# A change to a kernel

A Trainium2 kernel in Tile. Each change is traced through the code before it is run; then its result is given, and at the end why.

## The inputs

From the reference program:

~~~python
D_MODEL = 1024
BATCH = 1
SEQ = 512
DEPTH = 2
GRID_W = 64
NA_HEADS = 8
NA_HEAD_DIM = 64
NA_WIDTH = NA_HEADS * NA_HEAD_DIM
NA_ROWS = 8
NA_COLS = 16
Q_BLOCK_COLS = 16
KEY_BAND_COLS = Q_BLOCK_COLS + NA_COLS
N_COL_BLOCKS = GRID_W // Q_BLOCK_COLS
F_GROUPS = 4
F_GROUP_DIM = 128
F_WIDTH = F_GROUPS * F_GROUP_DIM
IN_COLS = 3 * NA_WIDTH + F_WIDTH + 2 * D_MODEL
D_FF = 2816
RMS_EPS = 1e-6
kernel_name = "hybrid_na_fnet_macaron_encoder"
_drawn_inputs = setup_inputs
def setup_inputs(seed: int = 0) -> dict:
    key = jax.random.key(seed)
    ks = jax.random.split(key, 20)
    L, D, F = DEPTH, D_MODEL, D_FF
    def w(k, shape, fan_in, mult=1.0):
        return jax.random.normal(k, shape, jnp.float32) * (mult * fan_in ** -0.5)
    def gain(k, shape):
        return 1.0 + 0.05 * jax.random.normal(k, shape, jnp.float32)
    return {
        "x": jax.random.normal(ks[0], (BATCH, SEQ, D), jnp.float32),
        "ffn1_norm": gain(ks[1], (L, D)),
        "ffn1_w_in": w(ks[2], (L, D, 2 * F), D),
        "ffn1_w_out": w(ks[3], (L, F, D), F),
        "mix_norm": gain(ks[4], (L, D)),
        "mix_w_in": w(ks[5], (L, D, IN_COLS), D),
        "mix_gate_bias": 0.1 * jax.random.normal(ks[6], (L, 2, D), jnp.float32),
        "na_rpb": 0.5 * jax.random.normal(ks[7], (L, NA_HEADS, 2 * NA_ROWS - 1, 2 * NA_COLS - 1), jnp.float32),
        "na_w_out": w(ks[8], (L, NA_WIDTH, D), NA_WIDTH),
        "f_w_out": w(ks[9], (L, F_WIDTH, D), F_WIDTH),
        "mix_w_o": w(ks[10], (L, D, D), D),
        "ffn2_norm": gain(ks[11], (L, D)),
        "ffn2_w_in": w(ks[12], (L, D, 2 * F), D),
        "ffn2_w_out": w(ks[13], (L, F, D), F),
        "final_norm": gain(ks[14], (D,)),
    }
def setup_inputs(seed=0):
    import zlib
    import numpy as np
    out = dict(_drawn_inputs(seed))
    spreads = {}
    factors = {'mix_gate_bias': 2.792}
    for name, (base, spread) in spreads.items():
        noise = np.random.default_rng([zlib.crc32(name.encode()), seed]).standard_normal(out[name].shape)
        drawn = base * np.exp(spread * noise) if base else spread * noise
        out[name] = __import__('jax').numpy.asarray(drawn.astype(out[name].dtype))
    for name, factor in factors.items():
        out[name] = (out[name] * factor).astype(out[name].dtype)
    return out
~~~

## The kernel

This version passes the check below. Parts that the changes do not touch are left out, as marked.

~~~python
from contextlib import ExitStack, nullcontext
import numpy as np
import concourse.bass as bass
import concourse.tile as tile
from concourse import mybir
from concourse._compat import with_exitstack
F32 = mybir.dt.float32
F32R = mybir.dt.float32r
BF16 = mybir.dt.bfloat16
I32 = mybir.dt.int32
AF = mybir.ActivationFunctionType
ALU = mybir.AluOpType
AX = mybir.AxisListType
P = 128
D = 1024
T = 512
L = 2
DT = D // P
TB = T // P
# ... lines 20 to 26 left out
AHEAD = 2
# ... lines 28 to 33 left out
def _granules():
    names, at = [], {}
    def put(*key):
        at[key] = len(names)
        names.append(key)
# ... lines 39 to 77 left out
):
    nc = tc.nc
    V, S, G, PE = nc.vector, nc.scalar, nc.gpsimd, nc.tensor
# ... lines 81 to 83 left out
    wp = ctx.enter_context(tc.tile_pool(name="wp", bufs=1))
    kp = ctx.enter_context(tc.tile_pool(name="kp", bufs=1))
    pp = ctx.enter_context(tc.tile_pool(name="pp", bufs=8, space=bass.MemoryType.PSUM))
# ... lines 87 to 91 left out
    def slot(dt=F32, s="k", shape=(4, 256)):
        return kp.tile([P, *shape], dt, tag="k", name=nm(s), bufs=23)
    def hilo(s):
        t = slot(F32R, s, (2, T))
        return t[:, 0, :], t[:, 1, :]
    def bank(s="ps"):
        return pp.tile([P, T], F32, tag="ps", name=nm(s))
    def pair(s="ps"):
        return [bank(s), bank(s)]
    x = cp.tile([P, TB, D], F32, tag="x", name="x")
# ... lines 102 to 106 left out
    warm = slot(BF16, "warm", (T,))
    V.memset(warm, 0.0)
    S.activation(warm[:, 0:1], ones, AF.Tanh)
# ... lines 110 to 112 left out
    class Raw:
        def __init__(self, key, n=1024, plus=None):
            self.key, self.n, self.plus, self.t = key, n, plus, None
        def load(self, parts=1):
            if self.t is None:
# ... lines 118 to 123 left out
    class Item:
# ... lines 125 to 135 left out
        def prep(self, nxt):
            n = self.raw.n
            hi = wp.tile([P, 1024], F32R, tag="whi", name=nm("whi"), bufs=3)[:, 0:n]
# ... lines 139 to 141 left out
            if self.neg:
                S.activation(hi, t, AF.Copy, scale=-1.0)
                self.last = V.scalar_tensor_tensor(lo, t, -1.0, hi.bitcast(F32), ALU.mult, ALU.subtract)
            else:
                for c in range(0, n, n // self.parts):
                    cs = slice(c, c + n // self.parts)
                    S.activation(hi[:, cs], t[:, cs], AF.Copy)
                    if nxt:
                        nxt.summed()
                    self.last = V.tensor_tensor(lo[:, cs], t[:, cs], hi[:, cs].bitcast(F32), ALU.subtract)
# ... lines 152 to 154 left out
    def stage_items():
        items, st = [], 0
        def add(*a, **k):
            items.append(Item(*a, stage=st, **k))
# ... lines 159 to 216 left out
    class Stream:
# ... lines 218 to 222 left out
        def fetch(self, to):
            n = len(self.items)
            while self.loaded < min(to, n) and self.items[self.loaded].stage <= self.stage:
                self.items[self.loaded].load()
                self.loaded += 1
        def prep(self, to):
            n = len(self.items)
            while self.prepped < min(to, n) and self.items[self.prepped].stage <= self.stage:
                self.fetch(self.prepped + self.depth)
                ahead = self.items[self.prepped + 1 : min(self.prepped + 2, self.loaded)]
                self.items[self.prepped].prep(ahead[0] if ahead else None)
# ... lines 234 to 239 left out
        def next(self, ahead=AHEAD):
            self.prep(self.pos + 1 + ahead)
            it = self.items[self.pos]
            self.pos += 1
            return it.out
    ws = Stream()
    raw_pool = [None]
    def mm3(ps, lh, ll, rh, rl, start, stop, again=False):
        PE.matmul(ps, lh, rh, start=start, stop=False, skip_group_check=again)
        PE.matmul(ps, lh, rl, start=False, stop=False, skip_group_check=again)
        PE.matmul(ps, ll, rh, start=False, stop=stop, skip_group_check=again)
    def split(hi, lo, src, scale=None):
        if scale is None:
            S.activation(hi, src, AF.Copy)
            V.tensor_tensor(lo, src, hi.bitcast(F32), ALU.subtract)
            return
        S.activation(hi, src, AF.Copy, scale=scale)
        V.scalar_tensor_tensor(lo, src, scale, hi.bitcast(F32), ALU.mult, ALU.subtract)
# ... lines 258 to 268 left out
    class Norm:
# ... lines 270 to 278 left out
        def squares(self, i, j, bs=(0, 1)):
            for tb in [2 * j + b for b in bs]:
                junk = sp.tile([P, T], BF16, tag="junk", name=nm("junk"), bufs=2)
                k = 4 * i + tb
                S.activation(junk, x[:, tb, i * T : (i + 1) * T], AF.Square, accum_out=self.ssq[:, k : k + 1])
        def tiles(self, i):
            if self.h[i] is None:
                self.h[i] = np_.tile([P, 4, T], F32R, tag="xh", name=nm("xh"), bufs=2)
                self.l[i] = np_.tile([P, 4, T], F32R, tag="xl", name=nm("xl"), bufs=2)
        def given(self, i, k, src):
            self.tiles(i)
            g = self.gain(4 * i + k)
            split(self.h[i][:, k, :], self.l[i][:, k, :], src, g)
            for j in range(2):
                if (i, j) not in self.raw:
                    self.raw[i, j] = slot(F32, "xr")
                V.tensor_scalar(self.raw[i, j][:, k, :], src[:, j * 256 : (j + 1) * 256], g, None, ALU.mult)
        def later(self, *quads):
            self.due += quads
        def settle(self):
            while self.due:
                self.quad(*self.due.pop(0))
        def quad(self, i, j):
            self.quad_high(i, j)()
        def quad_high(self, i, j):
# ... lines 304 to 306 left out
            raw = self.raw[i, j] = slot(F32, "xr")
            for k2 in range(2):
# ... lines 309 to 313 left out
                for k in range(2):
                    kt = 2 * k2 + k
                    S.activation(raw[:, kt, :], tr[:, k, :], AF.Copy, scale=self.gain(4 * i + kt))
            S.activation(hq, raw, AF.Copy)
            return lambda: V.tensor_tensor(lq, raw, hq.bitcast(F32), ALU.subtract)
# ... lines 319 to 321 left out
        def terms(self, tb):
            e, f = small("e", 1), small("ef", 1)
            V.tensor_scalar(e, self.ssq[:, tb : tb + 1], 1.0 / D, EPS, ALU.mult, ALU.add)
            V.tensor_scalar(f, e, -0.5, None, ALU.mult)
            return e, f
        def inverse(self, tb, e, f):
            b = self.ssq[:, 4 + tb : 5 + tb]
            q, mh, r, t = small("sq", 1), small("mh", 1), small("inv", 1), small("rt", 1)
            self.inv[tb] = r
            S.activation(q, b, AF.Sqrt, scale=1.0 / D, bias=e)
            yield
            V.tensor_scalar(mh, b, -0.5 / D, f, ALU.mult, ALU.add)
            V.reciprocal(r, q)
            yield
            V.tensor_scalar(t, r, r, mh, ALU.mult, ALU.mult)
            V.tensor_scalar(r, t, 1.5, r, ALU.add, ALU.mult)
            yield
        def inverses(self, a):
# ... lines 340 to 343 left out
            yield
            V.tensor_scalar(ms, ms, 1.0 / D, EPS, ALU.mult, ALU.add)
            S.activation(q, ms, AF.Sqrt)
            yield
            V.reciprocal(r, q)
            yield
            V.tensor_tensor(t, r, r, ALU.mult)
            yield
            V.scalar_tensor_tensor(t, t, -0.5, ms, ALU.mult, ALU.mult)
            yield
            V.scalar_tensor_tensor(r, t, 1.5, r, ALU.add, ALU.mult)
            yield
# ... lines 356 to 364 left out
        def rstd_steps(self):
# ... lines 366 to 369 left out
            S.activation(q, ms, AF.Sqrt)
            yield
# ... lines 372 to 375 left out
            yield
# ... lines 377 to 381 left out
        def spread(self, R):
# ... lines 383 to 385 left out
            src = bass.AP(tensor=row.tensor, offset=row.offset, ap=[[0, P], [1, T]])
            G.dma_start(out=R, in_=src)
    def late_low(parts, again=False):
        for ps, lh, ll, rh, _, start, _ in parts:
            PE.matmul(ps, lh, rh, start=start, stop=False, skip_group_check=again)
            PE.matmul(ps, ll, rh, start=False, stop=False, skip_group_check=again)
        for ps, lh, _, _, rl, _, stop in parts:
            PE.matmul(ps, lh, rl, start=False, stop=stop, skip_group_check=again)
    def product(ps, acts, kts, start, stop=True, again=False, hook=None, by_block=False, ahead=AHEAD):
        h, l, off = acts
        n = (len(kts) + 1) // 2
        def granule(i, w, b):
            res = []
            for k, kt in enumerate(kts[2 * i : 2 * i + 2]):
                c, z = slice(off + b * P, off + (b + 1) * P), slice(k * T, (k + 1) * T)
                res.append((
# ... lines 402 to 405 left out
        if by_block:
            w = [ws.next() for _ in range(n)]
# ... lines 408 to 411 left out
        for i in range(n):
            w = ws.next(AHEAD if i < n - 1 else ahead)
# ... lines 414 to 420 left out
    def product_T(ps, acts, start):
        h, l, off = acts
        c = slice(off, off + 256)
        wh, wl = ws.next()
        for part in range(2):
            for m in range(2):
                to = ps[:, m * 256 : (m + 1) * 256]
                for k in range(4):
                    z = slice(k * 256 + m * P, k * 256 + (m + 1) * P)
                    if part:
                        PE.matmul(to, wl[:, z], h[:, k, c], start=False, stop=k == 3, skip_group_check=True)
                    else:
                        one = start and m == 0 and k == 0
                        PE.matmul(to, wh[:, z], h[:, k, c], start=one, stop=False, skip_group_check=True)
                        PE.matmul(to, wh[:, z], l[:, k, c], start=False, stop=False, skip_group_check=True)
# ... lines 436 to 438 left out
    def parts(src, s):
        h, l = slot(F32R, s + "h"), slot(F32R, s + "l")
        split(h, l, src)
        return h, l, 0
    K4 = list(range(4))
    def snap(ps):
        t = slot(F32, "sn", (2, T))
        for b in range(2):
            S.activation(t[:, b, :], ps[b], AF.Copy)
        return t
    def less(ps, t):
        for b in range(2):
            res = V.tensor_tensor(t[:, b, :], ps[b], t[:, b, :], ALU.subtract)
        return res
    def combos(norm, t4):
# ... lines 454 to 459 left out
        def combine(m):
            p, a, b, op = {
                5: ((0, 0), (0, 0), (0, 1), ALU.subtract),
                7: ((0, 1), (0, 1), (1, 1), ALU.subtract),
                6: ((0, 0), (1, 1), (0, 0), ALU.add),
                4: ((1, 0), (1, 0), (0, 0), ALU.subtract),
            }[m]
            V.tensor_tensor(raw[p], raw[a], raw[b], op)
            yield
            if m != 4 or not t4:
                acts[m] = (slot(F32R, f"t{m}h"), slot(F32R, f"t{m}l"), 0)
            h, l, _ = acts[m]
            S.activation(h, raw[p], AF.Copy)
            yield
            V.tensor_tensor(l, raw[p], h.bitcast(F32), ALU.subtract)
            yield
        return acts, combine
    def stage_ffn(norm, nxt, late):
        hx, lx = norm.h, norm.l
        at = {}
        def at_tile(h, j, c):
            if (h, j, c) not in at:
                at[h, j, c] = slot(F32, "at")
            return at[h, j, c]
        def to_at(a, j, f0, n):
            for q in range(0, n, 2):
# ... lines 486 to 491 left out
                if places[1] == (h, c, i + 1):
                    S.activation(at_tile(h, j, c)[:, i : i + 2, :], tr, AF.Copy)
                else:
                    for k, (h, c, i) in enumerate(places):
                        S.activation(at_tile(h, j, c)[:, i, :], tr[:, k, :], AF.Copy)
# ... lines 497 to 500 left out
        def plain(kt, w, kk, js):
            wh, wl = w
            c = slice(kk * T, (kk + 1) * T)
            i, k = divmod(kt, 4)
            parts = []
            for j in js:
                for b in range(2):
                    t = slice((2 * j + b) * P, (2 * j + b + 1) * P)
                    parts.append((pcl[j][b], hx[i][:, k, t], lx[i][:, k, t], wh[:, c], wl[:, c], kt == 0, kt == DT - 1))
# ... lines 510 to 514 left out
        if first:
            for g in range(2):
                w = ws.next()
                for kk in range(2):
                    plain(2 * g + kk, w, kk, (0, 1))
            w2 = [ws.next(), ws.next()]
# ... lines 521 to 524 left out
            with tc.manual_schedule(engines={mybir.EngineType.DVE, mybir.EngineType.Activation}):
                b11, b12, b21, b22 = raw[0, 0], raw[0, 1], raw[1, 0], raw[1, 1]
                V.tensor_tensor(b11, b11, b12, ALU.subtract)
                V.tensor_tensor(b12, b12, b22, ALU.subtract)
# ... lines 529 to 533 left out
                V.tensor_tensor(b21, b21, b22, ALU.subtract)
                acts[6] = parts(b22, "t2")
                ws.prep(ws.pos + 3)
# ... lines 537 to 540 left out
        def plain_out():
            for j in range(2):
                th = slot(F32, "th", (2, 256))
                for b in range(2):
                    c = 2 * j + b
                    S.activation(th[:, b, :], pcl[j][b][:, 0:256], AF.Tanh, scale=norm.rh[:, c : c + 1])
# ... lines 547 to 551 left out
                late_at.append((th, j, 0, 2))
        def settle_at():
            while late_at:
                to_at(*late_at.pop(0))
        def gate(g, j):
            th = slot(F32, "th", (2, T))
            for b in range(2):
                c = 2 * j + b
                S.activation(th[:, b, :], g[:, b, :], AF.Tanh, scale=norm.rh[:, c : c + 1])
# ... lines 561 to 568 left out
        def hl(src, c, s):
            n = len(CHUNK[0][c])
            h, l = slot(F32R, s + "h"), slot(F32R, s + "l")
            split(h[:, 0:n, :], l[:, 0:n, :], src)
# ... lines 573 to 576 left out
        def update(ps, i, j, sign, bs=(0, 1)):
# ... lines 578 to 581 left out
        for c in range(3):
            steps.append((1, c, lambda c=c: part(0, 0, c)))
        for c in range(3):
            steps.append((2, c, lambda c=c: part(1, 0, c)))
        for c in range(3):
            steps.append((5, c, lambda c=c: comb(part(0, 0, c), part(0, 0, c), part(0, 1, c), ALU.subtract)))
            steps.append((6, c, lambda c=c: comb(part(0, 0, c), part(0, 0, c), part(1, 1, c), ALU.add)))
            steps.append((7, c, lambda c=c: comb(part(0, 1, c), part(0, 1, c), part(1, 1, c), ALU.subtract)))
            steps.append((3, c, lambda c=c: part(1, 1, c)))
        for c in range(3):
            steps.append((4, c, lambda c=c: comb(part(1, 0, c), part(1, 0, c), part(0, 0, c), ALU.subtract)))
# ... lines 593 to 610 left out
        def half_gate(g, j):
            r = R[:, j * 256 : (j + 1) * 256].unsqueeze(1).to_broadcast([P, 2, 256])
            th = slot(F32, "th", (2, 256))
            V.tensor_tensor(g, g, r, ALU.mult)
            S.activation(th, g, AF.Tanh, scale=0.5)
            V.scalar_tensor_tensor(g, th, 1.0, g, ALU.add, ALU.mult)
            return r
        def half_times(g, r, u, to, j):
            V.tensor_tensor(to, u, r, ALU.mult)
            V.tensor_tensor(at_tile(0, j, 0)[:, 0:2, :], g, to, ALU.mult)
        def first_block():
            f0 = 2
            def snap_T(ps):
                t = slot(F32, "sn", (2, 256))
                S.activation(t, ps.rearrange("p (m t) -> p m t", m=2), AF.Copy)
                return t
            def less_T(ps, t):
                V.tensor_tensor(t, ps.rearrange("p (m t) -> p m t", m=2), t, ALU.subtract)
# ... lines 629 to 632 left out
            if len(norm.due) == 2:
                norm.quad(*norm.due.pop(0))
# ... lines 635 to 639 left out
            sb = snap(pb)
# ... lines 641 to 660 left out
            less(pa, sb)
# ... lines 662 to 666 left out
            times(z2, [sb[:, 0, :], sb[:, 1, :]], 1)
# ... lines 668 to 675 left out
            late_at.extend([(z2, 1, f0, 4), (z1, 0, f0, 4)])
        if not first:
            R = slot(F32, "R", (2, T))[:, 0, :]
            first_block()
        for jb in range(0 if first else 1, NB):
            f0 = 2 + 4 * jb
            if first and jb == 0:
                with tc.manual_schedule(engines={mybir.EngineType.DVE, mybir.EngineType.Activation}):
# ... lines 684 to 692 left out
                    sb = snap(pb)
                    norm.rstd()
            else:
                pa, pb, s1, sb = two(jb)
# ... lines 697 to 706 left out
            less(pa, sb)
# ... lines 708 to 710 left out
            times(z2, [sb[:, 0, :], sb[:, 1, :]], 1)
# ... lines 712 to 717 left out
        if late or nxt.mix:
            tc.keep_in_program_order(S.activation(small("sq", 1), ones, AF.Sqrt))
        ps = {}
        for i, (m, c, _) in enumerate(steps):
# ... lines 722 to 727 left out
            if m == 4 and c == 0 and nxt.mix:
                make(i + 2)
                ws.finish_stage()
                swap_pools(1)
            product(
                ps[key], made.pop(i), list(range(len(CHUNK[0][c]))), c == 0 and m in (1, 2, 3, 5, 7), c == 2,
# ... lines 734 to 750 left out
            if m == 4 and c == 0 and late:
                gf[0] = slot(F32, "gf", (D,))
# ... lines 753 to 774 left out
            elif late:
                with (
                    tc.issue_after(ws.items[-1].last.ins),
                    tc.manual_schedule(engines={mybir.EngineType.DVE, mybir.EngineType.Activation}),
                ):
                    ready = nxt.inverses(2)
                    next(ready)
                    gained(2, 0)
                    next(ready)
# ... lines 784 to 786 left out
                    scaled(nxt, 2)
                    update(ps[7], 1, 0, 1, (0,))
                    nxt.squares(1, 0, (0,))
                    root = [nxt.inverse(b, *nxt.terms(b)) for b in range(2)]
                    next(root[0])
                    gained(3, 0)
                    gained(3, 1)
                    scaled(nxt, 3)
                    update(ps[7], 1, 0, 1, (1,))
                    nxt.squares(1, 0, (1,))
                    next(root[1])
                    next(root[0])
                    gained(0, 0)
                    next(root[0])
                    gained(0, 1)
                    scaled(nxt, 0)
                    next(root[1])
                    next(root[1])
# ... lines 805 to 813 left out
    def half(tb, i=None):
        c = slice(0, D) if i is None else slice(i * T, (i + 1) * T)
        return ob[tb][:, c], x[:, tb, c], gf[0][:, c], out[:, tb, c]
    def gained(tb, i):
        if tb not in ob:
            ob[tb] = slot(F32, "o", (D,))
        o_, v, g, _ = half(tb, i)
        V.tensor_tensor(o_, v, g, ALU.mult)
    def scaled(norm, tb):
        o_, _, _, to = half(tb)
        S.activation(o_, o_, AF.Copy, scale=norm.inv[tb])
        nc.sync.dma_start(out=to, in_=o_)
    def whole(norm, tb, i):
        if tb not in ob:
            ob[tb] = slot(F32, "o", (D,))
        o_, v, g, to = half(tb, i)
        V.scalar_tensor_tensor(o_, v, norm.inv[tb], g, ALU.mult, ALU.mult)
        nc.sync.dma_start(out=to, in_=o_)
    def stage_mixer(l, norm, nxt):
# ... lines 833 to 842 left out
        def constants():
            for _ in range(2):
                dfs.append(hilo("dft"))
            rt = slot(F32, "rot", (2, T))
            for hl in range(2):
                for c in range(2):
                    tc.keep_in_program_order(G.dma_start(out=dfs[c][hl], in_=dft[hl, c]))
                src = bass.AP(tensor=rot.tensor, offset=rot.offset + hl * T, ap=[[0, P], [1, T]])
                rots.append(rt[:, hl, :])
                tc.keep_in_program_order(G.dma_start(out=rots[hl], in_=src))
        def proj_T(scale, ahead=AHEAD):
            ps = bank()
            wh, wl = ws.next(ahead)
            for kt in range(DT):
                c = slice(kt * P, (kt + 1) * P)
                mm3(ps, wh[:, c], wl[:, c], *xs[kt], kt == 0, kt == DT - 1)
            def out():
                t = tmp(s="q")
                V.tensor_tensor(t, ps, R, ALU.mult)
                hi, lo = hilo("q")
                if scale is None:
                    S.activation(hi, t, AF.Copy)
                else:
                    S.activation(hi, t, AF.Copy, scale=scale)
                def rest():
                    if scale is None:
                        V.tensor_tensor(lo, t, hi.bitcast(F32), ALU.subtract)
                    else:
                        V.scalar_tensor_tensor(lo, t, scale, hi.bitcast(F32), ALU.mult, ALU.subtract)
# ... lines 872 to 877 stand in the diff
            steps = {m: combine(m) for m in (5, 6, 7, 4)}
            def step(m, n=1):
                for _ in range(n):
                    next(steps[m])
            step(5)
            def t1():
                step(5, 2)
                norm.squares(1, 0)
            pa = pair("A")
            product(pa, acts[1], K4, True, hook=t1)
            root = norm.rstd_steps()
            next(root)
            ws.items[ws.prepped + 1].summed()
            next(root)
            norm.spread(R)
            ws.prep(ws.pos + 3)
            low10 = norm.quad_high(*norm.due.pop(0))
            s1 = snap(pa)
            norm.low01()
            step(6, 2)
            pb = pair("B")
            product(pb, acts[5], K4, True, hook=low10)
            sb = snap(pb)
            S.activation(small("sq", 1), ones, AF.Exp)
            step(6)
            q0 = proj_T(DH**-0.5)
            step(7, 2)
# ... lines 905 to 909 left out
            step(4)
            pc = pair("C")
            product(pc, acts[2], K4, True)
            q[0] = q0()
            q1 = proj_T(DH**-0.5)
            k0 = k0()
            less(pc, s1)
            k[0] = k0()
            product(pb, acts[3], K4, False, again=True)
            q1 = q1()
            less(pb, s2)
            uh, ul = slot(F32R, "uh", (2, T)), slot(F32R, "ul", (2, T))
            S.activation(uh, s2, AF.Copy)
            q[1] = q1()
            norm.flip()
            product(pa, acts[7], K4, False, again=True, hook=lambda: V.tensor_tensor(ul, s2, uh.bitcast(F32), ALU.subtract))
            constants()
            S.activation(mir, mirror, AF.Copy)
            flipped = []
            for c in range(2):
                pm = bank()
                PE.matmul(pm, mir, uh[:, 1 - c, :], start=True, stop=False)
                PE.matmul(pm, mir, ul[:, 1 - c, :], start=False, stop=True)
                t = tmp(s="uf")
                S.activation(t, pm, AF.Copy, scale=norm.rflip[:, c : c + 1])
                flipped.append(t)
            less(pa, sb)
# ... lines 937 to 942 stand in the diff
                    hi, lo = hilo("u")
                    S.activation(hi, w, AF.Copy)
                    us[c].append((hi, lo))
                    rest.append((lo, w, hi))
# ... lines 947 to 955 stand in the diff
            for par in range(2):
                cs = slice(par * 256, (par + 1) * 256)
                for c in range(2):
                    uh, ul = u[c][par]
                    dh, dl = dfs[c]
                    mm3(ps[:, cs], uh[:, gs], ul[:, gs], dh[:, cs], dl[:, cs], c == 0, c == 1)
            return ps
        def rotated(ps, hook=None):
            m1, m2, b_ = tmp(s="m1"), tmp(s="m2"), tmp(s="bt")
            V.tensor_tensor(m1, ps, rots[0], ALU.mult)
            V.tensor_tensor(m2, ps, rots[1], ALU.mult)
            if hook:
                hook()
            V.tensor_tensor(b_[:, 0:256], m1[:, 0:256], m2[:, 256:512], ALU.add)
            V.tensor_tensor(b_[:, 256:512], m1[:, 256:512], m2[:, 0:256], ALU.subtract)
            return b_
        def high_of(t, s):
            hi, lo = hilo(s)
            S.activation(hi, t, AF.Copy)
            def low_of():
                V.tensor_tensor(lo, t, hi.bitcast(F32), ALU.subtract)
                return hi, lo
            return low_of
        def four_ch(b):
            bh, bl = b
            p1, p2 = bank(), bank()
            mm3(p1[:, 0:258], ch[:, 0, 0, :], ch[:, 0, 1, :], bh[:, 0:258], bl[:, 0:258], True, True)
            mm3(p2[:, 0:256], ch[:, 1, 0, :], ch[:, 1, 1, :], bh[:, 256:512], bl[:, 256:512], True, True)
            return p1, p2
        def four_q(p2):
            qs = tmp(s="fq")
            V.memset(qs[:, 0:1], 0.0)
            S.activation(qs[:, 1:256], p2[:, 1:256], AF.Copy)
            return qs
        def four_y(p1, qs):
            y = tmp(s="fy")
            V.tensor_tensor(y[:, 0:256], p1[:, 0:256], qs[:, 0:256], ALU.subtract)
# ... lines 993 to 995 left out
        def four_high(y):
            hi, lo = hilo("y")
            yv = y.rearrange("p (r b c) -> p b r c", r=8, b=8)
            hv = hi.rearrange("p (b r c) -> p b r c", b=8, r=8)
            S.activation(hv, yv, AF.Copy)
            def low_of():
                V.tensor_tensor(lo.rearrange("p (b r c) -> p b r c", b=8, r=8), yv, hv.bitcast(F32), ALU.subtract)
# ... lines 1003 to 1005 left out
        def bias_for(hp):
            bms[hp] = []
            for e in range(2):
                res = mp.tile([P, 3, 256], F32, tag="bm", name=nm("bm"), bufs=4)
                nc.sync.dma_start(out=res, in_=bias_in[(l * NH + 2 * hp + e)])
                bms[hp].append(res)
        def att_scores(i):
            hp, pr = divmod(i, 2)
            (qh, ql), (kh, kl) = q[hp], k[hp]
            ps = [bank(), bank()]
            for jj in range(2):
                j = 2 * pr + jj
                ks = slice(BAND[j] * 64, BAND[j] * 64 + 256)
                qs = slice(j * P, (j + 1) * P)
                for i, (a, b) in enumerate(((qh, kh), (qh, kl), (ql, kh))):
                    for e in range(2):
                        r = slice(64 * e, 64 * e + 64)
                        PE.matmul(
                            ps[e][:, jj * 256 : (jj + 1) * 256], a[r, qs], b[r, ks], start=i == 0, stop=i == 2
                        )
            return ps
        class Probs:
# ... lines 1028 to 1032 left out
            def maxes(self, e):
                hp, pr = divmod(self.i, 2)
                for jj in range(2):
                    c, z = slice(jj * 256, (jj + 1) * 256), 2 * e + jj
                    V.tensor_tensor_reduce(
                        self.s[e][:, c], self.ps[e][:, c], bms[hp][e][:, pr + jj, :], -1.0, -NEG, ALU.add, ALU.min,
                        self.nmx[:, z : z + 1],
                    )
            def exps(self, e):
                for jj in range(2):
                    c, z = slice(jj * 256, (jj + 1) * 256), 2 * e + jj
                    t = self.s[e][:, c]
                    S.activation(t, t, AF.Exp, scale=-1.0, bias=self.nmx[:, z : z + 1], accum_out=self.sm[:, z : z + 1])
            def inverse(self, e):
                V.reciprocal(self.rs[:, 2 * e : 2 * e + 2], self.sm[:, 2 * e : 2 * e + 2])
            def scaled(self, e):
                for jj in range(2):
                    c, z = slice(jj * 256, (jj + 1) * 256), 2 * e + jj
                    S.activation(self.s[e][:, c], self.s[e][:, c], AF.Copy, scale=self.rs[:, z : z + 1])
        def att_probs(i, ps):
            p_ = Probs(i, ps)
            for e in range(2):
                p_.maxes(e)
            for e in range(2):
                p_.exps(e)
                p_.inverse(e)
            for e in range(2):
                p_.scaled(e)
            return p_.s
        def transposed(s_):
            res = []
            for jj in range(2):
                pt = bank()
                for e in range(2):
                    for c in range(2):
                        PE.transpose(
                            pt[:, (2 * c + e) * P : (2 * c + e + 1) * P],
                            s_[e][:, jj * 256 + c * P : jj * 256 + (c + 1) * P], ident,
                        )
                res.append(pt)
            return res
        def att_trans(s_):
            res = []
            for pt in transposed(s_):
                hi, lo = hilo("p")
                with tc.high_priority():
# ... lines 1079 to 1085 stand in the diff
            for jj in range(2):
                ph, pl = p_[jj]
                for c in range(2):
# ... lines 1089 to 1094 stand in the diff
                r = slice(64 * e, 64 * e + 64)
                split(oh[r], ol[r], pv[r, :, e, :])
# ... lines 1097 to 1103 stand in the diff
                    pt_[i] = att_trans(sc.pop(i))
            if hp < 4:
                ps = [att_scores(i) for i in (2 * hp, 2 * hp + 1)]
                for i, p in zip((2 * hp, 2 * hp + 1), ps):
                    sc[i] = att_probs(i, p)
        def rows_of(src, tb, w, kts=range(4), ps=None):
            ps = bank() if ps is None else ps
            t = slice(tb * P, (tb + 1) * P)
            for kt in kts:
                h_, l_ = src[kt]
                wh, wl = w[kt // 2]
                c = slice((kt % 2) * T, (kt % 2 + 1) * T)
# ... lines 1116 to 1125 stand in the diff
                        two = [rows_of(src, b, w, (0, 1, 2)) for b in range(2)]
                ps = rows_of(src, tb, w, (3,), two[tb]) if ahead and tb < 2 else rows_of(src, tb, w)
                S.activation(to[i, tb // 2][:, tb % 2, :], ps, AF.Copy)
                yield
        def gate_block(i, bias, acts, after):
            r = norm.r
            def arg(src, which, j):
                t = src if src is not None else slot(F32, "ga", (2, T))
                for b in range(2):
                    c = 2 * j + b
                    V.scalar_tensor_tensor(
                        t[:, b, :], pa[b] if src is None else t[:, b, :], r[:, c : c + 1],
                        bias[which][:, i * T : (i + 1) * T], ALU.mult, ALU.add,
                    )
                S.activation(t, t, AF.Tanh, scale=0.5)
                return t
            def gated(t, y):
                V.scalar_tensor_tensor(y, t, 1.0, y, ALU.add, ALU.mult)
            done = []
            def both(j):
                if j in done and (i, j) in ns:
                    V.tensor_tensor(fs[i, j], fs[i, j], ns[i, j], ALU.add)
                done.append(j)
            def with_f(t, j):
                gated(t, fs[i, j])
                both(j)
            def with_n(t, j):
# ... lines 1153 to 1158 left out
            for m in ORDER:
# ... lines 1160 to 1163 left out
                elif m == 5:
                    pb = pair("B")
                    product(pb, acts[5], K4, True)
                    sb = snap(pb)
# ... lines 1168 to 1176 left out
                elif m == 7:
                    product(pa, acts[7], K4, False, again=True)
                    less(pa, sb)
                    with_f(arg(sb, 1, 1), 1)
                elif m == 3:
                    product(pb, acts[3], K4, False, again=True)
                    less(pb, s2)
                    with_n(arg(s2, 0, 1), 1)
                else:
                    product(pa, acts[4], K4, False, again=True)
                    with_f(arg(None, 1, 0), 0)
                if m in after:
                    after[m]()
            return ga if (i, 0) not in ns else [fs[i, 0], fs[i, 1]]
        def merge(i, ga, w, j):
            for b in range(2):
                ps = rows_of(o, 2 * j + b, w)
                g = ga[j][:, b, :]
                V.scalar_tensor_tensor(g, g, 1.0, ps, ALU.add, ALU.mult)
            V.tensor_tensor(ga[j], ga[j], fs[i, j], ALU.add)
        mq = {}
        def to_channels(i, ga, j):
            mq[i, j] = slot(F32, "mq")
            for q in range(2):
                tr = bank("tr").rearrange("p (a b) -> p a b", a=2)
                for k in range(2):
                    for b in range(2):
                        d = (2 * q + k) * P
                        PE.transpose(tr[:, k, b * P : (b + 1) * P], ga[j][:, b, d : d + P], ident)
# ... lines 1206 to 1245 stand in the diff
                p0.maxes(0)
                p0.maxes(1)
                p0.exps(0)
                p1.maxes(0)
                p0.inverse(0)
                p0.exps(1)
                p1.maxes(1)
                p0.inverse(1)
# ... lines 1254 to 1261 stand in the diff
                    nc.sync.dma_start(out=t[0:64].bitcast(F32), in_=vt[s][64:128].bitcast(F32))
                    nc.sync.dma_start(out=t[64:128].bitcast(F32), in_=vt[s + 1][0:64].bitcast(F32))
                    vs.append(t)
                bias_for(1)
                f0, f1 = four_ch(b_[0]), four_ch(b_[1])
                g0, g1 = four_q(f0[1]), four_q(f1[1])
                k2 = k2()
                y0 = four_y(f0[0], g0)
                p1.exps(0)
                p1.exps(1)
                y1 = four_y(f1[0], g1)
                y0 = four_high(y0)
                y1 = four_high(y1)
                fp = [four_pos(2), four_pos(3)]
                def inverses():
                    p1.inverse(0)
                    p1.inverse(1)
                bt = [rotated(fp[0], inverses)]
                p1.scaled(0)
                p1.scaled(1)
                q3 = proj_T(DH**-0.5, 0)
                bh = [high_of(bt[0], "b")]
                bt.append(rotated(fp[1]))
                ts = transposed(p0.s) + transposed(p1.s)
                bh.append(high_of(bt[1], "b"))
                q3 = q3()
                ws.prep(ws.pos + 1)
                ph = [high_of(t, "p") for t in ts]
                ph = [h() for h in ph]
                pt_ = {0: ph[0:2], 1: ph[2:4]}
                p2, p3 = [Probs(i, att_scores(i)) for i in (2, 3)]
                k3 = proj_T(None, 1)
                p2.maxes(0)
                p2.maxes(1)
                p2.exps(0)
                p2.exps(1)
                b_ = [bh[0]()]
                p3.maxes(0)
                p2.inverse(0)
                p2.inverse(1)
                p3.maxes(1)
                b_.append(bh[1]())
                p2.scaled(0)
                p2.scaled(1)
                yf += [y0(), y1()]
                f0, f1 = four_ch(b_[0]), four_ch(b_[1])
                g0, g1 = four_q(f0[1]), four_q(f1[1])
                k3 = k3()
                y0 = four_y(f0[0], g0)
# ... lines 1311 to 1333 stand in the diff
        f_some(1)
        B = {(i, j): [z[i].bitcast(F32)[:, :, j * 256 : (j + 1) * 256] for z in (hx, lx)] for i in range(2) for j in range(2)}
        def minus(p, q, s):
            t = [slot(F32, s), slot(F32, s)]
            for z in range(2):
                V.tensor_tensor(t[z], p[z], q[z], ALU.subtract)
                yield t
            V.tensor_tensor(t[0], t[0], t[1], ALU.add)
            yield t
        att_next(3)
        f_some(2)
        att_outs(2)
        f_some(1)
        first = minus(B[0, 0], B[0, 1], "t1")
        next(first)
        att_next(4)
        swap_pools(0)
        next(first)
        f_some(1)
        att_outs(3)
        t12, _ = next(first)
        ws.prep(ws.pos + 2)
        bias = []
        for which in range(2):
            b_ = slot(F32, "gb", (D,))
            src = bass.AP(tensor=gbias.tensor, offset=gbias.offset + (2 * l + which) * D, ap=[[0, P], [1, D]])
            nc.sync.dma_start(out=b_, in_=src)
            bias.append(b_)
        acts = {1: (hx[0], lx[0], 0), 2: (hx[1], lx[1], 0), 3: (hx[1], lx[1], 256), 4: (hx[0], lx[0], 256)}
        def high(src, s):
            h = slot(F32R, s + "h")
            S.activation(h, src, AF.Copy)
            return h
        def low(h, src, s):
            l_ = slot(F32R, s + "l")
            V.tensor_tensor(l_, src, h.bitcast(F32), ALU.subtract)
            return h, l_, 0
        with tc.manual_schedule(engines={mybir.EngineType.DVE, mybir.EngineType.Activation}):
            h1 = high(t12, "t1")
            ws.prep(ws.pos + 3)
            third = minus(B[0, 1], B[1, 1], "t3")
            next(third)
# ... lines 1376 to 1379 left out
            next(third)
            acts[6] = low(h2, t12, "t2")
            w = [ws.next(), ws.next()]
        for _ in fill(o, ns, 0, w):
            pass
        def behind_weights():
            return tc.issue_after(ws.items[ws.prepped - 1].last.ins)
        def third_parts():
            with behind_weights():
                t3, _ = next(third)
                h3 = high(t3, "t3")
                acts[7] = low(h3, t3, "t3")
        def fourth():
            with behind_weights():
                V.tensor_tensor(t12, B[1, 0][0], t12, ALU.subtract)
# ... lines 1395 to 1400 left out
        a5 = combo(m00, m00, m01, ALU.subtract, "m5")
        w = [ws.next(), ws.next()]
        merge(1, ga1, w, 1)
        merge(1, ga1, w, 0)
        pa = pair("wA")
        product(pa, a1, K4, True, hook=lambda: to_channels(1, ga1, 1))
# ... lines 1407 to 1415 left out
        V.tensor_tensor(m01, m01, m11, ALU.subtract)
# ... lines 1417 to 1420 left out
        with tc.manual_schedule(engines={mybir.EngineType.PE}):
            with tc.manual_schedule(engines={mybir.EngineType.DVE}):
                put(pc, 0, 0, 1, (0,))
                product(pa, a6, K4, False, again=True, ahead=1)
# ... lines 1425 to 1427 left out
                a4 = combo(m10, m10, m00, ALU.subtract, "m4")
# ... lines 1429 to 1435 left out
        product(pa, a4, K4, False, again=True, hook=lambda: nxt.quad(0, 1))
# ... lines 1437 to 1439 left out
    def put(ps, i, j, sign, bs=(0, 1)):
# ... lines 1441 to 1447 left out
    def mix_raw(n):
        return slot(F32, "raw", (1024,))
    scope_pool = [None]
    def swap_pools(kind, fetch=True):
# ... lines 1452 to 1461 left out
        if fetch:
            ws.enter(ws.stage + 1)
    S.dma_start(out=gn, in_=gains)
    swap_pools(0, False)
    norm = Norm(0)
    with tc.manual_schedule(engines={mybir.EngineType.SP}):
        for kts in ((0,), (1,), (2, 3), (4, 5), (6, 7)):
            src = slot(F32, "xt", (2, T))[:, 0 : len(kts), :]
            nc.sync.dma_start(out=src, in_=xtr[:, kts[0] : kts[-1] + 1, :])
            ws.fetch(kts[-1] // 2 + 1)
            for k, kt in enumerate(kts):
                norm.given(*divmod(kt, 4), src[:, k, :])
        ws.fetch(6)
        for tb in range(TB):
            nc.sync.dma_start(out=x[:, tb, :], in_=xin[:, tb, :])
        nc.sync.dma_start(out=idents, in_=ident_in)
        ws.fetch(10)
# ... lines 1479 to 1481 left out
        norm, nxt = nxt, Norm(3 * l + 2)
        stage_mixer(l, norm, nxt)
        norm, nxt = nxt, Norm(3 * l + 3)
        stage_ffn(norm, nxt, l == L - 1)
        norm = nxt
# ... lines 1487 to 1495 left out
def _weights(g):
    wst = np.zeros((len(GRAN), P, 1024), np.float32)
    for l in range(L):
        for w in (1, 2):
# ... lines 1500 to 1510 left out
            for j in range(NB):
                c0 = 256 + T * j
                for i in range(2):
                    k1, k2 = (2 * i, 2 * i + 1), (4 + 2 * i, 5 + 2 * i)
                    for q, m, k in (("a", gate, k1), ("b", gate, k2), ("c", up, k1), ("d", up, k2)):
# ... lines 1516 to 1527 left out
        def four(name, i, w1, c1, w2, c2):
            for z in range(2):
                k1, k2 = (2 * z, 2 * z + 1), (4 + 2 * z, 5 + 2 * z)
                for q, m, c, k in (("a", w1, c1, k1), ("b", w1, c1, k2), ("c", w2, c2, k1), ("d", w2, c2, k2)):
# ... lines 1532 to 1576 left out
def kernel(**inputs):
    import concourse.bacc as _bacc
    from concourse.bass_utils import run_bass_kernel_spmd as _run
# ... lines 1580 to 1582 left out
    xin = np.ascontiguousarray(xp.reshape(TB, P, D).transpose(1, 0, 2))
# ... lines 1584 to 1597 left out
    o = nc.dram_tensor("out_0_dram", (P, TB, D), F32, kind="ExternalOutput").ap()
# ... lines 1599 to 1604 left out
~~~

## The check

Each version is built for the chip and then run in the instruction-level simulator with its race detector on. The run must end, and the outputs must be finite and agree with the reference within bounds. A version can fail by a data race, a semaphore race, a deadlock, NaN or inf, wrong values, a read of memory that it has not written, or a refusal by the build. The simulator fills memory that was never written with NaN and refuses most reads of bytes that still belong to an earlier tile. Tile gives a tile its slot at its first write; tiles of one tag take their slots in the order in which the code first writes them, while other ready work may be reordered; a deadlock over slots is found when the kernel is built.

## Change 1, to the kernel above

~~~diff
--- before.py
+++ after.py
@@ -872,6 +872,14 @@
                     return hi, lo
                 return rest
             return out
+        vt = [None] * TB
+        def v_high(b, src):
+            vt[b] = slot(F32R, "v", (2, T))
+            S.activation(vt[b][:, 0, :], src, AF.Copy, scale=norm.r[:, b : b + 1])
+        def v_low(b, src):
+            V.scalar_tensor_tensor(
+                vt[b][:, 1, :], src, norm.r[:, b : b + 1], vt[b][:, 0, :].bitcast(F32), ALU.mult, ALU.subtract
+            )
         def proj_UV():
             acts, combine = combos(norm, None)
             ws.depth = 8
@@ -937,6 +945,8 @@
             k1 = proj_T(None)
             us, rest = [[], []], []
             for c in range(2):
+                v_high(2 + c, sb[:, c, :])
+            for c in range(2):
                 for op in (ALU.add, ALU.subtract):
                     w = tmp(s="ue")
                     V.scalar_tensor_tensor(w, s1[:, c, :], norm.r[:, c : c + 1], flipped[c], ALU.mult, op)
@@ -947,9 +957,11 @@
                     if len(rest) > 1:
                         l_, w_, h_ = rest.pop(0)
                         V.tensor_tensor(l_, w_, h_.bitcast(F32), ALU.subtract)
+            for c in range(2):
+                v_low(2 + c, sb[:, c, :])
             product(pa, acts[4], K4, False, again=True)
             ws.depth = FETCH
-            return us, rest[0], k1, [pa[0], pa[1], sb[:, 0, :], sb[:, 1, :]]
+            return us, rest[0], k1, [pa[0], pa[1]]
         def four_pos(g):
             ps = bank()
             gs = slice(g * P, (g + 1) * P)
@@ -1079,7 +1091,7 @@
                     split(hi, lo, pt)
                 res.append((hi, lo))
             return res
-        def att_out(i, p_):
+        def att_pv(i, p_):
             hp, pr = divmod(i, 2)
             po = bank()
             hs = slice(hp * P, (hp + 1) * P)
@@ -1089,6 +1101,9 @@
                     vh, vl = vch[BAND[2 * pr + jj] + 2 * c]
                     cs = slice(c * 256, (c + 1) * 256)
                     mm3(po[:, jj * 256 : jj * 256 + 256], vh[:, hs], vl[:, hs], ph[:, cs], pl[:, cs], c == 0, c == 1)
+            return po
+        def att_split(i, po):
+            hp, pr = divmod(i, 2)
             pv = po.rearrange("p (a e q) -> p a e q", a=2, e=2)
             oh, ol = [z[:, pr * 256 : pr * 256 + 256].rearrange("p (a q) -> p a q", a=2) for z in o[hp]]
             for e in range(2):
@@ -1097,7 +1112,7 @@
         def att_outs(hp):
             o.append(hilo("o"))
             for i in (2 * hp, 2 * hp + 1):
-                att_out(i, pt_.pop(i))
+                att_split(i, att_pv(i, pt_.pop(i)))
         def att_next(hp):
             if hp:
                 for i in (2 * hp - 2, 2 * hp - 1):
@@ -1116,10 +1131,10 @@
                 mm3(ps, h_[:, t], l_[:, t], wh[:, c], wl[:, c], kt == 0, kt == 3)
             return ps
         fs, ns = {}, {}
-        def fill(src, to, i, w=None):
-            ahead = w is not None
+        def fill(src, to, i, w=None, tbs=range(TB)):
+            ahead = src is o
             w = w or [ws.next(), ws.next()]
-            for tb in range(TB):
+            for tb in tbs:
                 if tb % 2 == 0:
                     to[i, tb // 2] = slot(F32, "fs", (2, T))
                     if ahead and tb == 0:
@@ -1206,40 +1221,38 @@
                 S.activation(mq[i, j][:, 2 * q : 2 * q + 2, :], tr, AF.Copy)
         yf = []
         def f_rows():
-            for i in range(2):
-                yield from fill(yf, fs, i)
+            yield from fill(yf, fs, 0, first_f, range(1, TB))
+            yield from fill(yf, fs, 1)
+        def f_mm():
+            first_f.extend([ws.next(), ws.next()])
+            ps = rows_of(yf, 0, first_f)
+            def copied():
+                fs[0, 0] = slot(F32, "fs", (2, T))
+                S.activation(fs[0, 0][:, 0, :], ps, AF.Copy)
+            return copied
+        first_f = []
         f_fill = f_rows()
         def f_some(n):
             for _ in range(n):
                 next(f_fill)
-        vt = [None] * 4
         with tc.manual_schedule(engines={mybir.EngineType.DVE, mybir.EngineType.Activation}):
             u, (ul_, uw, uh_), k1, vsrc = proj_UV()
-            def v_high(b):
-                vt[b] = slot(F32R, "v", (2, T))
-                S.activation(vt[b][:, 0, :], vsrc[b], AF.Copy, scale=norm.r[:, b : b + 1])
-            def v_low(b):
-                V.scalar_tensor_tensor(
-                    vt[b][:, 1, :], vsrc[b], norm.r[:, b : b + 1], vt[b][:, 0, :].bitcast(F32), ALU.mult, ALU.subtract
-                )
             with tc.manual_schedule(engines={mybir.EngineType.PE}):
                 V.tensor_tensor(ul_, uw, uh_.bitcast(F32), ALU.subtract)
                 fp = [four_pos(0), four_pos(1)]
                 bias_for(0)
-                v_high(0)
-                v_high(1)
+                v_high(0, vsrc[0])
+                v_high(1, vsrc[1])
                 k1 = k1()
                 bt = [rotated(fp[0])]
-                v_high(2)
-                v_high(3)
                 bh = [high_of(bt[0], "b")]
                 bt.append(rotated(fp[1]))
                 bh.append(high_of(bt[1], "b"))
                 k[1] = k1()
                 b_ = [bh[0](), bh[1]()]
                 q2 = proj_T(DH**-0.5)
-                v_low(0)
-                v_low(1)
+                v_low(0, vsrc[0])
+                v_low(1, vsrc[1])
                 p0, p1 = [Probs(i, att_scores(i)) for i in range(2)]
                 q2 = q2()
                 k2 = proj_T(None, 1)
@@ -1254,8 +1267,6 @@
                 p0.scaled(0)
                 p0.scaled(1)
                 q[2] = q2()
-                v_low(2)
-                v_low(3)
                 vs = []
                 for s in range(3):
                     t = slot(F32R, "vs", (2, T))
@@ -1311,23 +1322,32 @@
                 p3.exps(0)
                 y1 = four_y(f1[0], g1)
                 y0 = four_high(y0)
+                p3.inverse(0)
                 yf.append(y0())
+                p3.exps(1)
                 y1 = four_high(y1)
-                p3.exps(1)
+                p3.inverse(1)
                 yf.append(y1())
+                p3.scaled(0)
+                p3.scaled(1)
                 k[2] = k2()
                 q[3] = q3()
-                p3.inverse(0)
-                p3.inverse(1)
-                p3.scaled(0)
-                p3.scaled(1)
                 k[3] = k3()
-                sc = {2: p2.s, 3: p3.s}
                 vch = {i: (t[:, 0, :], t[:, 1, :]) for i, t in ((0, vt[0]), (1, vs[0]), (2, vt[1]), (3, vs[1]), (4, vt[2]), (5, vs[2]), (6, vt[3]))}
-        bias_for(2)
-        att_outs(0)
-        f_some(1)
-        att_next(2)
+                bias_for(2)
+                o.append(hilo("o"))
+                po = [att_pv(i, pt_.pop(i)) for i in range(2)]
+                f_row = f_mm()
+                att_split(0, po[0])
+                ts = transposed(p2.s) + transposed(p3.s)
+                ph = [high_of(t, "p") for t in ts[0:2]]
+                pt_[2] = [h() for h in ph]
+                att_split(1, po[1])
+                ph = [high_of(t, "p") for t in ts[2:4]]
+                pt_[3] = [h() for h in ph]
+                f_row()
+                ps = [att_scores(i) for i in (4, 5)]
+        sc = {i: att_probs(i, z) for i, z in zip((4, 5), ps)}
         bias_for(3)
         f_some(2)
         att_outs(1)
~~~

### Trace

1. The diff, hunk by hunk.
 - 872: `vt`, `v_high`, `v_low` move up and take `src`.
 - 937 and 947: blocks 2 and 3 of v are made from `sb` inside `proj_UV`. They take two tag "k" slots earlier, and the return list shrinks to `pa[0], pa[1]`.
 - 1079 to 1097: `att_out` becomes `att_pv` (PE, one bank) and `att_split` (ACT and DVE).
 - 1116: `fill` gets `tbs`, and `ahead` becomes `src is o`.
 - 1206: `f_rows` starts row 1 from `first_f`. `f_mm` takes two weight granules and row 0's matmuls; its closure copies them out.
 - 1206 to 1254: the `v_high` and `v_low` calls move.
 - 1311: p3's steps are reordered. Bias 2, PV of 0 and 1, row 0, transposes of p2 and p3, and scores 4 and 5 enter the manually ordered block.

2. Names in the v hunks. `v_high(2 + c, sb[:, c, :])` comes after `less(pa, sb)`, which writes `sb`. `norm.r` is already read in the same place by `V.scalar_tensor_tensor(w, s1[:, c, :], norm.r...)`. `v_low` reads the high half written on ACT, and Tile puts the semaphore between them. `vsrc[0]` and `vsrc[1]` are still `pa[0]` and `pa[1]`. `vt` is filled at 2, 3, then 0, 1, all before `vs` reads `vt[s]` and `vt[s + 1]`. These moves close.

3. Does `fill` still cover every row once? Before the change, `f_some` runs 1+2+1+2+1+1 = 8 rows. Now `f_mm` does row (0,0), and 2+1+2+1+1 = 7 remain. `f_rows` yields 3 (tb 1 to 3) plus 4, which is 7. For tb = 1, `to[0, 0]` is needed and `tb % 2 == 0` does not make it, but `copied()` set `fs[0, 0]` and `f_row()` ran earlier. `first_f` is evaluated when the generator first runs, when it holds two entries. `ahead` is False for `yf`, as before. For `fill(o, ns, 0, w)` it stays True. Row counts close.

4. Attention names. `pt_[0]` and `pt_[1]` are popped by `att_pv`; `pt_[2]` and `pt_[3]` are set for `att_outs(1)`. `sc` holds 4 and 5 for `att_next(3)`. `bias_for(2)` precedes `att_probs(4, ...)`. Tag "bm" has four buffers, and bias 0 and 1 are finished by the p0 to p3 maxes. All closes.

5. PSUM tag "ps" has 8 banks. In PE order the new tail takes `po[0]`, `po[1]`, row 0, and four transpose banks, 7 in all. `att_scores(4)` and `att_scores(5)` need 4 more. One may be free; at least three must come from banks released by `att_split(0, po[0])`, the `high_of` reads, `att_split(1, ...)` and `f_row()`. Those releases are all ACT and DVE work that stands later in the manual ACT/DVE order than the `f_mm()` call. Question: does anything inside `f_mm` hold ACT back?

6. The weights taken in `f_mm`: `first_f.extend([ws.next(), ws.next()])`. `next` runs `self.prep(self.pos + 1 + ahead)` with AHEAD = 2. Name the first F granule n. `k3 = proj_T(None, 1)` took n-1 with ahead 1, so prep reached n+1 (exclusive): n is prepared, and pos is n.
 - First `next()`: prep to n+3, so n+1 and n+2 are prepared. Tag "whi" has `bufs=3`. n+1 takes the slot of n-2 and n+2 that of n-1, both read by matmuls earlier on PE (the projections q3 and k3). This closes.
 - Second `next()`: pos is n+1, prep to n+4, so n+3 is prepared. Its `hi` tile is the fourth after n and needs n's slot.

7. Who still reads n? `rows_of` uses `w[kt // 2]`, so n serves kt 0 and 1 of every tb. `f_mm` does only tb = 0. The rest is in `fill(yf, fs, 0, first_f, range(1, TB))`: tb 1 and 2 at `f_some(2)` after the block, and tb 3 at the `f_some(1)` after `att_outs(1)`. So `S.activation(hi[:, cs], t[:, cs], AF.Copy)` of n+3 cannot start until the tb = 3 matmuls are complete.

8. Could the stage limit keep n+3 from being prepared here? `prep` stops at items whose stage is above `self.stage`. A granule carries 1024 columns, two kts of T = 512, so rows i = 0 use n and n+1, and rows i = 1 use n+2 and n+3. Rows i = 1 begin at the `f_some(2)` after `att_next(3)`, which precedes `swap_pools(0)`, where the stage advances. n+3 must therefore belong to the current stage, and the limit does not hold it back. Lines 234 to 239 of `prep` are left out; nothing printed moves its ACT instructions.

9. The order on ACT. The call sits within `tc.manual_schedule(engines={DVE, Activation})`, which keeps program order, and the Trainium skill describes ScalarE's queue as strict FIFO. So `att_split(0, po[0])`, `high_of(...)` and `f_row()` stand behind the `hi` copy of n+3.
 - ACT: n+3's hi waits for PE's row tb = 3.
 - PE: row tb = 3 comes after the scores of 4 and 5, which are in PE's manual block, and its bank is requested after theirs in tag "ps".
 - The scores need at least three banks whose releases are ACT copies behind n+3's hi.
 This is a cycle: ACT to PE to ACT.

10. Does this contradict the passing code's pair fetches? Formerly `f_some(1)` took its pair in `fill` outside the manual block, where n+3's copy may be placed after other ready work. `w = [ws.next(), ws.next()]` before `fill(o, ns, 0, w)` ends its manual block, so no ordered ACT instruction stands behind it. In the manual tail the older code uses small looks ahead, `proj_T(DH**-0.5, 0)`, `ws.prep(ws.pos + 1)` and `proj_T(None, 1)`, which never need the slot of a granule read later. The new call is the one that does.

11. Slots of tag "k", briefly. Near the new tail about q2, q3, k2, k3 (4), v (7), p of 0 and 1 (4), yf (4), o (1) are live, 20 of 23. PV releases four before the last new `hilo("p")` tiles. `tmp` storage is not printed, so nothing more rests on this.

12. Forecast. The data names, row counts and v moves hold. The weight ring does not: granule n+3 needs n's buffer within a fixed ACT order, while n's last readers are beyond PSUM banks that the same ACT order must free. It depends on no timing, and the build should find the slot deadlock before any value is computed.

Verdict before the run: it deadlocks (chance of passing: 10 in 100).

### Result

The version deadlocked.

~~~text
DeadlockException: Deadlock detected!
Tile whi_775_3960 (needed by I-3962, InstActivation from kernel.py::148) is waiting for a slot of tag 'whi' of pool 'wp' (bufs=3); all of that tag's slots are held by whi_752_3818, whi_771_3952, whi_773_3956.
Tile ps_788_4020 (needed by I-4022, InstMatmult from kernel.py::1035) is waiting for a slot of tag 'ps' of pool 'pp' (bufs=8); all of that tag's slots are held by ps_769_3926, ps_770_3939, ps_777_3964, ps_778_3981, ps_779_3986, ps_780_3991, ps_781_3996, ps_787_4019.
If the tiles on a line above must be live at the same time, raise bufs= for their tag or give some of them another tag.
  line 1619, in kernel: with tile.TileContext(nc) as tc:
~~~

## Trying a fix

Steps 6 to 9 found this: `whi_775_3960` is granule n+3, and the three `whi` holders are n, n+1 and n+2. The refused `ps_788_4020` is the second bank of `att_scores(4)`. The second `ws.next()` must stop at n+2 inside the manual block.

~~~diff
--- before.py
+++ after.py
@@ -1225,5 +1225,5 @@
             yield from fill(yf, fs, 1)
         def f_mm():
-            first_f.extend([ws.next(), ws.next()])
+            first_f.extend([ws.next(), ws.next(1)])
             ps = rows_of(yf, 0, first_f)
             def copied():
~~~

With `ws.next(1)` the second call preps to n+3 exclusive, already reached, so no high copy stands before the bank releases. Granule n+3 is next prepared when row i = 1 begins, after tb = 3 in program order and outside the block. The risk is tag "k": the raw tile of n+3 may stay live longer. The step's residents come to about 21 of 23, plus outstanding raws whose depth is not printed. Chance of passing: 72 in 100.

The patched version passed the check.

The run confirms that the patched program builds and passes the check; it was not run on a chip. The patch cures the fault for the check and gives up only the early preparation of n+3 and any load that `prep` would have started with it through `self.fetch(self.prepped + self.depth)`. The forecast's "no high copy stands before the bank releases" is false: those of n+1 and n+2, made by the first `ws.next()`, stand there, but their slots come free. Its tag "k" risk brought no failure. No other printed place shows the slip.

## Why change 1 failed

A granule prepared inside a block with fixed ACT order may take only a buffer whose last reader needs nothing that stands later in that order. The rule follows from the code: `bufs=3` for "whi", the bound in `prep`, and `manual_schedule`. Before the change the same two fetches stood in `fill`, outside the block, so the bank releases could be placed ahead of the waiting copy.

On a chip. The build stops while the instructions are being ordered, so no program exists and nothing reaches a chip.

The trace in hindsight. One count is false: step 6 calls the `hi` tile of n+3 the fourth after n, but it is the third after n (the fourth counting n itself); that it needs n's slot is right. Steps 6, 7 and 9 hold and decided the case. The scores bring the tail's banks to 7 + 4 = 11 against 8. The message settles step 8's doubt about the stage limit, since the tile of n+3 was requested. Step 11 left tag "k" open because `tmp` storage is not printed; the message lists no wait on "k", and the patched version passed.

To carry over. When a weight fetch with look-ahead moves into a block with fixed engine order, count the granules it prepares against the ring's buffers, and check whether the last reader of the granule whose buffer is taken depends on anything that later instructions of that same ordered engine produce or free, such as the PSUM banks here.
